# A change to a kernel

A Trainium2 kernel in raw Bass. Each change is traced through the code before it is run; then its result is given, and at the end why.

## The inputs

From the reference program:

~~~python
D_MODEL = 1024
BATCH = 1
SEQ = 512
DEPTH = 1
CHUNK = 64
N_META = 16
Q_BLOCK = 128
HEAD_DIM = 64
N_HEADS_FOX = 8
N_HEADS_SB = 8
WIDTH_FOX = N_HEADS_FOX * HEAD_DIM
WIDTH_SB = N_HEADS_SB * HEAD_DIM
D_FF = 2816
CONV_WIDTH = 3
EPS = 1e-6
SPLIT_SIZES = (WIDTH_FOX, WIDTH_FOX, WIDTH_FOX, N_HEADS_FOX,
               WIDTH_SB, WIDTH_SB, WIDTH_SB, D_MODEL, D_MODEL)
PROJ_WIDTH = sum(SPLIT_SIZES)
SPLIT_POINTS = tuple(sum(SPLIT_SIZES[:i + 1]) for i in range(len(SPLIT_SIZES) - 1))
GRID_W = 64
ATTN_HEADS = 8
ATTN_KV_HEADS = 2
ATTN_HEAD_DIM = 64
ATTN_WIDTH = ATTN_HEADS * ATTN_HEAD_DIM
KV_WIDTH = ATTN_KV_HEADS * ATTN_HEAD_DIM
ROPE_THETA = 10000.0
MLSTM_HEADS = 4
MLSTM_HEAD_DIM = 128
MLSTM_WIDTH = MLSTM_HEADS * MLSTM_HEAD_DIM
MLSTM_CHUNK = 64
CONV_WIDTH_2 = 5
N_GATES = 4 * MLSTM_HEADS
FORGET_BIAS_LO = 3.0
FORGET_BIAS_HI = 6.0
MIX_WIDTH = ATTN_WIDTH + MLSTM_WIDTH
IN_PROJ_WIDTH = ATTN_WIDTH + 2 * KV_WIDTH + 4 * MLSTM_WIDTH + N_GATES
def setup_inputs(seed=0):
    out = dict(first_inputs(seed))
    for name, value in second_inputs(seed + 1).items():
        if name != "x":
            out[name + "_2"] = value
    return out
def setup_inputs(seed=0):
    import zlib
    import numpy as np
    out = dict(_drawn_inputs(seed))
    spreads = {}
    factors = {'conv_b': 3.401,
     'b_ada_2': 2.848,
     'norm_mix_g_2': 8.0,
     'q_norm_g_2': 8.0,
     'k_norm_g_2': 8.0,
     'conv_b_2': 200.0,
     'mlstm_norm_g_2': 32.52,
     'norm_ffn_g_2': 6.052,
     'final_norm_g_2': 22.935}
    for name, (base, spread) in spreads.items():
        noise = np.random.default_rng([zlib.crc32(name.encode()), seed]).standard_normal(out[name].shape)
        drawn = base * np.exp(spread * noise) if base else spread * noise
        out[name] = jnp.asarray(drawn.astype(out[name].dtype))
    for name, factor in factors.items():
        out[name] = (out[name] * factor).astype(out[name].dtype)
    return out
~~~

## The kernel

This version passes the check below. Parts that the changes do not touch are left out, as marked.

~~~python
from contextlib import ExitStack
import numpy as np
import concourse.bass as bass
from concourse import mybir
F = mybir.dt.float32
R = mybir.dt.float32r
ALU = mybir.AluOpType
ACT = mybir.ActivationFunctionType
AX = mybir.AxisListType
P = 128
T1 = 528
Q0 = 12
TQ = T1 - Q0
T2 = 512
# ... lines 15 to 26 left out
CON_PARTS = (("id", 128), ("o1024", 1), ("o128", 1), ("one", 1), ("b_gt", 128), ("b_lt", 128),
             ("b_s", 128), ("b_tos", 128), ("perm", 128), ("b_s32", 32), ("hsel", 2), ("eps", 1),
# ... lines 29 to 34 left out
NCON = _at
# ... lines 36 to 127 left out
NORM_N = (T1, TQ, TQ, T2, T2, T2, T2)
# ... lines 129 to 149 left out
SEMS = (
    "w_hi", "w_lo", "half", "cst", "sq", "sum", "col", "eps", "pow", "spr", "rst", "xs", "xh", "xl",
# ... lines 152 to 162 left out
    "mm_o2", "ev_o2", "o2_s", "mm_w2a", "ev_w2a", "row_t",
# ... lines 164 to 176 left out
def build(nc, W, XT, VECS, CONS, ROPE, OUT):
    with ExitStack() as ctx:
        S = {n: ctx.enter_context(nc.semaphore(n)) for n in SEMS + DMA_SEMS}
# ... lines 180 to 188 left out
        con = sb(ctx, [P, NCON])
# ... lines 190 to 204 left out
        rst = sb(ctx, [P, T1])
# ... lines 206 to 227 left out
        ma = sb(b1, [P, 8, TQ])
        gt = [sb(b1, [P, TQ]) for _ in range(4)]
# ... lines 230 to 234 left out
        acc = [rst[:, 0:512], sq[0][:, 0:512], None, None]
        s_sb.close()
        s_b.close()
        mh = sb(s_m1, [P, 8, TQ], R, side="right")
        ml = sb(s_m1, [P, 8, TQ], R, side="right")
# ... lines 240 to 242 left out
        x2h = sb(s_f, [P, 8, TQ], R)
        x2l = sb(s_f, [P, 8, TQ], R)
        mo = sb(s_f, [P, 8, TQ])
# ... lines 246 to 253 left out
        uc = [sb(s_u, [P, TQ]) for _ in range(2)]
# ... lines 255 to 270 left out
        pm = [sb(b2, [P, T2]) for _ in range(2)] + [rst[:, 0:T2]]
# ... lines 272 to 284 left out
        sig = sb(b2, [P, 4, T2])
# ... lines 286 to 295 left out
        srow = sig[0:2, 0, :]
# ... lines 297 to 301 left out
        cv = [rst[:, 0:T2 + 4], tmp[1][:, 0:T2 + 4]]
        r_sq = [sq[0][:, 0:T2], sq[1][:, 0:T2], sig[:, 1, :]]
# ... lines 304 to 333 left out
        gc = rst[:, 0:T2]
# ... lines 335 to 343 left out
        def bank(b, n, rows=slice(0, P), off=0):
            return psf[rows, 512 * b + off:512 * b + off + n]
# ... lines 346 to 356 left out
        def C(name, rows=P):
            a, b = CON[name]
            return con[0:rows, a:b]
# ... lines 360 to 367 left out
        def norm_acc(i):
            return (tmp[1] if i in (2, 4) else rst)[:, 0:NORM_N[i]]
# ... lines 370 to 377 left out
        def _(sp_):
# ... lines 379 to 404 left out
            sp_.dma_start(con[:, :], CONS).then_inc(S["d_con"], 16)
# ... lines 406 to 431 left out
        def _(po):
            def rstd(i, n):
                po.wait_ge(S["eps"], i + 1)
# ... lines 435 to 454 left out
        def _(pe):
# ... lines 456 to 505 left out
            def norm_sums(i, b, off=0):
                n = NORM_N[i]
                pe.wait_ge(S["sum"], SUM0[i + 1])
                col_stat(norm_acc(i), n, b, True, C("o1024")[:, 0:1], off).then_inc(S["col"], 1)
            def norm_sum_of(i, b, k, off=0):
                n = NORM_N[i]
                pe.wait_ge(S["sq"], 8 * i + k + 1)
                col_stat(sq[k % 2][:, 0:n], n, b, k == 0, C("o1024")[:, 0:1], off).then_inc(S["col"], 1)
            def norm_total(i, b):
                n, ones = NORM_N[i], C("o1024").to_broadcast([P, P])
# ... lines 516 to 524 left out
            def norm_spread(i, b):
                pe.wait_ge(S["pow"], i + 1)
                col_spread(b, NORM_N[i], rcol).then_inc(S["spr"], 2 if i == 4 else 1)
# ... lines 528 to 681 left out
            HQ = (TQ // 2, TQ // 2)
# ... lines 683 to 834 left out
            pe.wait_ge(S["eps"], 2)
# ... lines 836 to 850 left out
            for q in range(2):
# ... lines 852 to 854 left out
                if q == 0:
                    pe.wait_ge(S["pow"], 3)
                    spread_aside(TQ).then_inc(S["spr"], 2)
# ... lines 858 to 917 left out
            pe.wait_ge(S["eps"], 4)
# ... lines 919 to 1012 left out
            def beside_attention(f, part):
                nonlocal w
                if part == 0:
# ... lines 1016 to 1021 left out
                    elif f <= 6:
                        pe.wait_ge(S["ev_o2"], f - 2)
# ... lines 1024 to 1277 left out
                for k in range(4):
                    wh, wl = (x[:, at + 128 * k:at + 128 * k + 128] for x in (wfh, wfl))
                    pe.matmul(out, wh, xh[:, k, :], start=(k == 0 and b in (0, 1)), stop=False, skip_group_check=True)
                    pe.matmul(out, wh, xl[:, k, :], start=False, stop=False, skip_group_check=True)
                    ins = pe.matmul(out, wl, xh[:, k, :], start=False, stop=(k == 3), skip_group_check=True)
                ins.then_inc(S["mm_gu"], 1)
            for f in range(NFAST):
                for b in range(7):
                    fast_product(f, b)
            def free_gu(b):
                if b == 0:
                    pe.wait_ge(S["gu_c"], 2 * NFAST - 2)
                if b == 4:
                    pe.wait_ge(S["gu_c"], 2 * NFAST)
            def turn_out(ks, ts):
                for t in ts:
                    for k in ks:
                        ins = pe.transpose(bank(2 * t + k // 4, 128, off=128 * (k % 4)), xg[:, k, 128 * t:128 * t + 128],
                                           C("id"))
                ins.then_inc(S["spr"], 1)
            def turn_beside(g, c):
                if g == 1 and c == 5:
                    pe.wait_ge(S["xs"], XG0 + 4)
                    turn_out(range(4), (0, 1))
            down(1, "down2", dh2, dl2, free_gu, turn_beside)
            norm_sums(6, 3, 384)
            norm_sum_of(6, 3, 6, 384)
            norm_sum_of(6, 3, 7, 384)
            turn_out(range(4), (2, 3))
            pe.wait_ge(S["xs"], XG0 + 8)
            turn_out(range(4, 8), (0, 2))
            turn_out(range(4, 8), (3,))
# ... lines 1310 to 1316 stand in the diff
                if n >= len(ORDER):
                    return
                width = W_AT[ORDER[n]][1]
                if n >= 2:
                    ac.wait_ge(S[USED[ORDER[n - 2]][0]], USED[ORDER[n - 2]][1])
                ac.wait_ge(S[f"d_w{n % 2}"], 16 * (n // 2 + 1))
                o = W_OFF.get(n, 0)
                ac.activation(whi[:, n % 2, o:o + width], wraw[:, n % 2, 0:width], ACT.Copy).then_inc(S["w_hi"], 1)
            def split_part(n, z):
                if z == 0:
                    ac.wait_ge(S[USED[ORDER[n - 2]][0]], USED[ORDER[n - 2]][1])
                    ac.wait_ge(S[f"d_w{n % 2}"], 16 * (n // 2 + 1))
                ac.activation(part_of(whi, n, z), part_of(wraw, n, z), ACT.Copy).then_inc(S["w_hi"], 1)
            def square(i, k, src, split_src=False):
                n, d = NORM_N[i], DIRECT[i]
                if len(d) == 8:
                    if k >= 2:
                        ac.wait_ge(S["col"], COL0[i] + k - 1)
                elif k == 0:
                    ac.activation(norm_acc(i), src, ACT.Square).then_inc(S["sq"], 1)
                    return
                elif k >= 3 and k - 2 in d:
                    ac.wait_ge(S["col"], COL0[i] + 2 + d.index(k - 2))
                elif k >= 3:
                    ac.wait_ge(S["sum"], SUM0[i] + k - 2)
                out = sq[k % 2][:, 0:n]
                ac.activation(halves(out) if split_src else out, src, ACT.Square).then_inc(S["sq"], 1)
            def eps(i, b, off=0):
                a, z = CON["eps"]
                nc_ = (NORM_N[i] + 127) // 128
                ac.wait_ge(S["col"], COL0[i + 1])
                ac.activation(rcol[:, 0:nc_], bank(b, nc_, off=off), ACT.Identity, bias=con[:, a:z]).then_inc(S["eps"], 1)
# ... lines 1349 to 1355 stand in the diff
            def spread_aside(i):
                n = NORM_N[i]
                ac.wait_ge(S["spr"], i + 1)
                ac.activation(rst[:, 0:512].rearrange("p (b n) -> p b n", b=4), ps[:, 0:4, 264:392], ACT.Copy)
                ac.activation(rst[:, 512:n], bank(3, n - 512, off=392), ACT.Copy).then_inc(S["rst"], 1)
            def apply_norm(a, n, shift, xh, k0=0, k1=8):
                for k in range(k0, k1):
                    ac.wait_ge(S["xs"], XS0[a] + k + 1)
                    if shift is None:
                        ac.activation(xh[:, k, 0:n], tmp[k % 2][:, 0:n], ACT.Copy).then_inc(S["xh"], 1)
                    else:
                        ac.activation(xh[:, k, 0:n], tmp[k % 2][:, 0:n], ACT.Identity, bias=shift(k)).then_inc(S["xh"], 1)
            for k in range(8):
                ac.dma_start(h[:, k, :], XT[k]).then_inc(S[f"d_h{k}"], 16)
            for k in range(8):
                if k % 2 == 0:
                    c = slice(256 * k, 256 * k + 512)
                    ac.wait_ge(S[FIRST_W[k // 2]], 16)
                    ac.activation(whi[:, 0, c], wraw[:, 0, c], ACT.Copy).then_inc(S["w_hi"], 1)
                if k == 0:
                    ac.wait_ge(S["d_vec"], 16)
                ac.wait_ge(S[f"d_h{k}"], 16)
                ac.activation(xuh[:, k, :], h[:, k, :], ACT.Copy, scale=V("g0", k)).then_inc(S["xh"], 1)
            square(0, 0, h[:, 0, :])
            square(0, 1, h[:, 1, :])
            split(1)
            for k in range(2, 8):
                square(0, k, h[:, k, :])
            ac.wait_ge(S["d_con"], 16)
            eps(0, 7, 264)
            spread_aside(0)
            ac.activation(ct[:, :], con[:, 0:T1], ACT.Copy, scale=0.0).then_inc(S["cst"], 1)
# ... lines 1388 to 1401 left out
            def evac_qk(g):
# ... lines 1403 to 1405 left out
                ac.activation(halves(qkb[:, g - 8, :]), pair(2, 264), ACT.Copy, scale=0.125 if g < 12 else 1.0
# ... lines 1407 to 1417 left out
            ac.activation(halves(cf), ps[0:8, 4:6, 0:264], ACT.Identity, bias=V("bf")[0:8, :]).then_inc(S["f_a"], 1)
            ac.preload_act_table_set(EXPLN)
# ... lines 1420 to 1423 left out
            ac.activation(cs, cs, ACT.Exp, scale=-1.0).then_inc(S["f_a"], 1)
            ac.wait_ge(S["f_a"], 3)
            ac.activation(cu, cs, ACT.Ln, bias=1.0).then_inc(S["f_a"], 1)
# ... lines 1427 to 1433 left out
            def fox_exp(n):
# ... lines 1435 to 1438 left out
                if n < 2:
                    ac.activation(b[:, :, :].rearrange("p a n -> p (a n)")[:, 0:T1], bank(4, T1), ACT.Exp,
                                  bias=fxmn[:, n:n + 1], scale=-1.0, accum_out=fxrs[:, n:n + 1]).then_inc(S["fx_ex"], 1)
                else:
                    L = 128 * ((n - 2) % 4) + 128
                    for x in range(2):
                        c = 2 * n + x
                        ac.activation(b[:, x, 0:L], bank(4 + x, L), ACT.Exp, bias=fxmn[:, c:c + 1], scale=-1.0,
# ... lines 1447 to 1453 left out
            def fox_normalise(n):
                L, c = (512, n) if n < 2 else (128 * ((n - 2) % 4) + 128, 2 * n)
                ac.wait_ge(S["fx_ri"], n + 1)
                ac.activation(fxb[n % 2][:, 0, 0:L], fxb[n % 2][:, 0, 0:L], ACT.Copy, scale=fxri[:, c:c + 1]
# ... lines 1458 to 1486 left out
            def sb_sigmoids(n):
# ... lines 1488 to 1497 left out
                ac.activation(dst[1], src, ACT.Sigmoid, scale=-1.0).then_inc(S["k_sg"], 1)
# ... lines 1499 to 1517 left out
            def fill_b(f):
                kind, n = FILL_B[f]
                if kind == "gate":
                    if n >= 4:
                        ac.wait_ge(S["ev_y"] if n < 12 else S["g_sum"], n - 3 if n < 12 else n - 11)
                    ac.wait_ge(S["mm_gate"], n + 1)
                    ac.activation(halves(gt[n % 4][:, :]), pair(0 if f < 20 else (2, 4, 6)[(f - 20) % 3], TQ // 2),
                                  ACT.Sigmoid).then_inc(S["ev_gate"], 1)
                elif n >= 8:
                    ac.wait_ge(S["g_sum"], n - 7)
                    ac.activation(mh[:, n - 8, :], ma[:, n - 8, :], ACT.Copy).then_inc(S["m_hi"], 1)
            for n in range(20):
                if n % 2 == 0:
                    split(AT["ga", 0] + n // 2 + 1)
                if n < 18:
                    sb_sigmoids(n)
                if n < 19:
                    fill_b(n)
                if n >= 2:
                    sb_out(n - 2)
                if 1 <= n <= 18:
                    sb_turned(n - 1)
                if n >= 17:
                    ob_high(n - 17)
            ob_high(3)
            fill_b(19)
            for f in range(20, 32):
                if f % 2 == 0:
                    split(AT["ga", 0] + f // 2 + 1)
                fill_b(f)
            def split_up1():
                n = AT["up", 1]
                ac.wait_ge(S["mm_wout"], 6)
                ac.wait_ge(S[f"d_w{n % 2}"], 16 * (n // 2 + 1))
                ac.activation(u1h, wraw[:, n % 2, 0:CH], ACT.Copy).then_inc(S["w_hi"], 1)
            for c in range(4):
                split(AT["wout", c] + 1)
# ... lines 1555 to 1561 stand in the diff
                    if j % 2:
                        ac.wait_ge(S["mm_wout"], j + 1)
                        ac.activation(halves(mo[:, j, 0:TQ]), pair(2, TQ // 2), ACT.Copy).then_inc(S["ev_wo_a"], 1)
                        ac.wait_ge(S["ev_wo_a"], (j + 1) // 2)
                    else:
                        ac.wait_ge(S["ev_wo_d"], j // 2 + 1)
                    if j < 7:
                        square(1, j, mo[:, j, 0:TQ])
            root(1, 4)
            ac.activation(shr[:, :, 0], modc[:, 0:8], ACT.Copy).then_inc(S["cst"], 1)
            for k in range(8):
                ac.wait_ge(S["rs_b"], k + 1)
                ac.activation(x2h[:, k, :], h[:, k, Q0:T1], ACT.Copy, scale=V("g2", k)).then_inc(S["xh"], 1)
                square(2, k, h[:, k, Q0:T1])
            split(AT["up", 2])
            eps(2, 7, 264)
            spread_aside(2)
            def narrow(d, v, ah, src, made):
                if v >= 4:
                    ac.wait_ge(S["mm_dn"], dn_used(d, v - 4))
                if d == 1 and v < 4:
                    ac.wait_ge(S["mm_gu"], fast_done(NFAST - 1, 2))
                ac.wait_ge(S[made], 22 if v in (2, 3) and d == 0 else v % 22 + 1)
                ac.activation(ah[v % 4][:, :], src[:, v % 22, :], ACT.Copy).then_inc(S["an_hi"], 1)
            for i in range(22):
                if i > 2:
                    split(AT["up", i] + 1)
                if i == 21:
                    narrow(0, 0, dh1, aF, "up_a")
                    narrow(0, 1, dh1, aF, "up_a")
                if i == 1:
                    split(AT["up", 3])
                ac.wait_ge(S["up_u"], 6 * i + 3)
                ac.activation(uu[0][:, :], uu[0][:, :], ACT.Gelu_apprx_tanh).then_inc(S["up_gl"], 1)
            for c in range(22):
                split(AT["down", c] + 1)
                for v in (2 * c + 2, 2 * c + 3):
# ... lines 1599 to 1605 stand in the diff
                            ac.wait_ge(S["mm_dn"], dn_count(0, 0, 10, b))
                            ac.activation(mo[:, b, 0:T2], bank(b, T2), ACT.Copy).then_inc(S["ev_dn_a"], 1)
                            ac.wait_ge(S["ev_dn_a"], (b + 1) // 2)
                        else:
                            ac.wait_ge(S["ev_dn_d"], b // 2 + 1)
                        square(3, b, mo[:, b, 0:T2])
                if c == 21:
                    for b in range(4, 8):
                        ac.wait_ge(S["mm_dn"], dn_count(0, 1, 10, b - 4))
                        square(3, b, bank(b, T2))
                        if b % 2:
                            ac.activation(mo[:, b, 0:T2], bank(b, T2), ACT.Copy).then_inc(S["ev_dn_a"], 1)
            split_part(AT["kq", 0], 0)
            root(3, 0)
            for k in range(8):
                ac.wait_ge(S["rs_b"], 8 + k + 1)
                ac.activation(xmh[:, k, :], X(k), ACT.Copy, scale=gm1[:, k:k + 1]).then_inc(S["xh"], 1)
                square(4, k, X(k))
                if k == 3:
                    split_part(AT["kq", 0], 1)
            eps(4, 7)
            ac.wait_ge(S["mm_q2"], 5)
            ac.activation(srow, bank(5, T2, slice(0, 2)), ACT.Copy).then_inc(S["ev_q2"], 1)
            spread(4, 7)
            ac.wait_ge(S["mm_q2"], 6)
            ac.activation(bcol[:, :], bank(6, 4), ACT.Copy).then_inc(S["ev_q2"], 1)
            def evac_q(n):
                if n == 4:
                    ac.wait_ge(S["mm_q2"], n + 4)
                    ac.activation(qk2[:, QT[n], :], bank(QB[n], T2), ACT.Copy).then_inc(S["ev_q2"], 1)
                    return
                c = (2, 0, 1, 3)[n]
# ... lines 1638 to 1640 left out
                ac.activation(qk2[:, QT[n], :], qk2[:, QT[n], :], ACT.Identity, bias=bcol[:, c:c + 1]).then_inc(S["ev_q2"], 1)
# ... lines 1642 to 1646 left out
            def rope_eps(n):
                a, z = CON["eps"]
                ac.wait_ge(S["r_col"], n + 1)
                ac.activation(rcq[:, 8 * n:8 * n + 8], bank(6, 8, off=8 * n), ACT.Identity, bias=con[:, a:z]
# ... lines 1651 to 1653 left out
                    ac.wait_ge(S["mm_v5"], 5 + t if c == 0 else 10 + 2 * t)
                    ac.activation(v2[:, t, 322 * c:322 * c + 322], bank(t if c == 0 else (13 + t) % 2, 322), ACT.Copy
                                  ).then_inc(S["ev_v5_a"], 1)
            def gqa_exp(u):
                p, t = divmod(u, 4)
                ac.wait_ge(S["gq_mx"], 2 * u + 2)
                for x in range(2):
                    c, r = 2 * u + x, 8 + 8 * p + 2 * t + x
                    if u >= 2:
                        ac.wait_ge(S["gq_tr"], c - 3)
                    ac.activation(gqb[u % 2][:, x, :], bank(score_banks(u) + x, T2), ACT.Exp, bias=gqmn[:, c:c + 1],
                                  scale=rcq[:, r:r + 1], accum_out=gqrs[:, c:c + 1]).then_inc(S["gq_ex"], 1)
            def gqa_turned(u):
                if u >= 2:
                    ac.wait_ge(S["gq_pv"], u - 1)
                ac.wait_ge(S["gq_tr"], 2 * u + 1)
                ac.activation(gqt[u % 2][:, 0, :], bank(6, T2), ACT.Copy).then_inc(S["gq_pa"], 1)
            def gqa_normalise(u):
                ac.wait_ge(S["gq_ri"], u + 1)
                ac.activation(gqb[u % 2][:, 0, :], gqb[u % 2][:, 0, :], ACT.Copy, scale=gqri[:, 2 * u:2 * u + 1]
                              ).then_inc(S["gq_na"], 1)
            def beside_attention(f):
                if f == 0:
                    ac.wait_ge(S["mm_gt"], 1)
                    ac.wait_ge(S["r_col"], 5)
                    ac.wait_ge(S["r_y"], 15)
                    ac.activation(G, bank(0, T2), ACT.Identity, bias=V("gb")).then_inc(S["gt_a"], 1)
                    ac.wait_ge(S["gt_a"], 1)
                    ac.activation(Gt, G, ACT.Abs).then_inc(S["gt_a"], 1)
                    ac.wait_ge(S["gt_a"], 2)
                    ac.activation(Gt, Gt, ACT.Exp, scale=-1.0).then_inc(S["gt_a"], 1)
                    ac.wait_ge(S["gt_a"], 3)
# ... lines 1686 to 1692 stand in the diff
                        ac.wait_ge(S["cv_u"], 5 * j - 5)
                    else:
                        ac.wait_ge(S["cv_z"], 2)
                    ac.wait_ge(S["mm_cv"], j + 1)
                    ac.activation(cv[j % 2][:, 2:2 + T2], bank(f % 2, T2), ACT.Copy).then_inc(S["cv_c"], 1)
                else:
                    evac_v5(1, f - 13)
            def conv_silu(ks):
                for k in ks:
                    ac.wait_ge(S["cv_u"], 5 * k + 5)
                    ac.activation(qkm[:, k, :], qkm[:, k, :], ACT.Silu).then_inc(S["cv_s"], 1)
            def prep(hd, piece):
                if piece < 4:
                    if hd == 1 and piece == 0:
                        ac.wait_ge(S["mm_v5"], 16)
                    if hd >= 2:
                        ac.wait_ge(S["ml_p"], 8 * (hd - 1))
                    ac.wait_ge(S["ml_s"], 4 * hd + piece + 1)
                    ac.activation(S_[hd % 2][:, piece, :], bank(0 if hd else (4, 5, 3, 4)[piece], T2), ACT.Copy,
                                  scale=P ** -0.5).then_inc(S["ev_s"], 1)
                else:
                    e = 2 * hd + piece - 4
                    if e >= 3:
                        ac.wait_ge(S["ml_d"], 4 * e - 8)
                        ac.wait_ge(S["ml_e"], 4 * e - 8)
                    ac.wait_ge(S["ml_b"], e + 1)
                    ac.activation(mb[e % 3][:, :], bank(5 if e == 1 else 2, T2), ACT.Copy, scale=-1.0
                                  ).then_inc(S["ev_b"], 1)
            for n in (0, 1):
                evac_q(n)
                rope_square(n)
            apply_norm(2, T2, lambda k: modc[:, k:k + 1], hnh, 0, 3)
# ... lines 1725 to 1735 left out
            ac.preload_act_table_set(EXPLN)
# ... lines 1737 to 1745 left out
            for u in range(17):
                if u >= 1:
                    beside_attention(u - 1)
                if u == 13:
                    split(gq_split(u))
                if u < 15:
                    gqa_exp(u + 1)
                if gq_split(u) is not None and u != 13:
                    split(gq_split(u))
                if u == 2:
                    for d in range(2):
                        ac.activation(mrow[d][:, :], con[:, 0:T2], ACT.Copy, scale=0.0).then_inc(S["mr_hi"], 1)
                if u == 6:
                    for d in range(2):
                        ac.wait_ge(S["row_t"], 4 * d + 3)
                        ac.wait_ge(S["mr_hi"], 2)
                        ac.activation(mrow[d][0:4, :], rowt[3 * d + 1][:, :], ACT.Copy).then_inc(S["mr_hi"], 1)
                if u < 16:
                    gqa_turned(u)
                if u < 15:
                    gqa_normalise(u + 1)
                if u >= 4 and u % 4 == 0:
                    p = u // 4 - 1
                    ac.wait_ge(S["gq_pv"], 4 * p + 4)
                    ac.activation(yah[:, p, :], bank(7, T2), ACT.Copy).then_inc(S["o_hi"], 1)
                if u == 8:
                    ac.wait_ge(S["gt_d"], 6)
                    ac.wait_ge(S["mr_lo"], 2)
                    ac.activation(ncol[:, :].rearrange("p (d h i) -> p d i h", d=2, h=4),
                                  bank(1, 32, off=32).rearrange("p (d i h) -> p d i h", d=2, h=4), ACT.Exp, scale=-1.0
                                  ).then_inc(S["gt_a"], 5)
                if u == 14:
# ... lines 1778 to 1783 stand in the diff
                    split(AT["wo2a", 0])
                if u == 16:
                    beside_attention(16)
            def weigh(u):
                hd, d, q, i = units[u]
                a0, a1 = span(d, i)
                x, m = pm[u % 3], mb[(2 * hd + d) % 3]
                r0, r1 = (a0 + 128, a1) if d == 0 else (a0, a1 - 128)
                if u >= 3:
                    ac.wait_ge(S["ml_n"], u - 2)
                if u % 4 == 0:
                    ac.wait_ge(S["ev_b"], 2 * hd + d + 1)
                if r0 < r1:
                    c = 16 * d + 4 * i + hd
                    ac.activation(x[:, r0 - a0:r1 - a0], m[:, r0:r1], ACT.Exp, bias=gcol[:, c:c + 1])
                ac.wait_ge(S["ml_d"], u + 1)
                ac.activation(x[:, 128 * i - a0:128 * i - a0 + 128], dg[u % 2][:, :], ACT.Exp).then_inc(S["ml_e"], 1)
            def tail(hd, phase):
                if phase == 0:
                    ac.wait_ge(S["tl_h"], 5 * hd + 3)
                    ac.activation(rb[1][:, :], hm[hd % 2][:, :], ACT.Square).then_inc(S["tl_sq"], 1)
                if phase == 1:
                    a, z = CON["eps"]
                    ac.wait_ge(S["tl_h"], 5 * hd + 4)
                    ac.activation(scol[:, 0:4], scol[:, 0:4], ACT.Identity, bias=con[:, a:z], scale=1 / 128
                                  ).then_inc(S["tl_q"], 1)
                if phase == 6:
                    ac.wait_ge(S["tl_y"], hd + 1)
                    ac.activation(yh[:, hd, :], rb[0][:, :], ACT.Copy).then_inc(S["y_hi"], 1)
            def beside():
                for c in range(4):
                    split(AT["wo2a", c] + 1)
# ... lines 1816 to 1839 left out
            def input_high(j):
# ... lines 1841 to 1845 left out
                ac.activation(xfh[:, j, :], X(j), ACT.Copy, scale=gm2[:, j:j + 1]).then_inc(S["xh"], 1)
# ... lines 1847 to 1858 left out
            eps(5, 7)
# ... lines 1860 to 1863 left out
            for k in range(8):
                s_ = modc[:, 24 + k:25 + k]
                ac.wait_ge(S["xs"], XS0[3] + k + 1)
                if k < 4:
                    ac.activation(b11h[:, k, :], z11[:, k, :], ACT.Identity, bias=s_)
                    ac.activation(b12h[:, k, :], z12[:, k, :], ACT.Identity, bias=s_).then_inc(S["xh"], 1)
                else:
                    ac.activation(b2xh[:, k - 4, :], z_[:, k, :], ACT.Identity, bias=s_).then_inc(S["xh"], 1)
# ... lines 1872 to 1898 left out
            ac.activation(gs[0], gs[0], ACT.Silu, bias=fcol[:, 0:1]).then_inc(S["gu_s"], 1)
# ... lines 1900 to 1938 left out
            for c in range(22):
# ... lines 1940 to 1943 left out
                if c % 11 == 10:
                    for m in range(4):
# ... lines 1946 to 1948 left out
                        ac.activation(xg[:, b, :], X(b), ACT.Copy, scale=V("fg", b)).then_inc(S["xs"], 1)
            eps(6, 3, 384)
            ac.wait_ge(S["an_lo"], 88)
            ac.wait_ge(S["pow"], 7)
            for t in range(4):
                ac.wait_ge(S["spr"], TURNED[2 * t])
                ac.activation(aG[:, 2 * t, :], bank(2 * t, 512), ACT.Copy, scale=rcol[:, t:t + 1]).then_inc(S["ev_dn_a"], 1)
        @block.vector
        def _(dv):
# ... lines 1958 to 1965 left out
            def add(i, k):
                n = NORM_N[i]
# ... lines 1968 to 1975 left out
            def norm_tiles(a, norm, n, src, gain, shift, xh, xl, k0=0, k1=8):
# ... lines 1977 to 1985 left out
                dv.wait_ge(S["rst"], norm + 1)
                for k in range(k0, k1):
                    if k >= 2:
                        dv.wait_ge(S["xl"], XH0[a] + k - 1)
                    dv.scalar_tensor_tensor(out=tmp[k % 2][:, 0:n], in0=src(k), scalar=gain(k), in1=rst[:, 0:n],
# ... lines 1991 to 2009 left out
            def evac_qk(g):
                dv.wait_ge(S["mm_qk"], g + 1)
                if g < 8:
                    dv.scalar_tensor_tensor(out=halves(qka[:, g, :]), in0=pair((2, 0, 4, 6)[g % 4], 264),
                                            scalar=-0.125 if g < 4 else 1.0, in1=halves(rst[:, :]), op0=ALU.mult,
# ... lines 2015 to 2026 left out
            dv.wait_ge(S["rst"], 1)
# ... lines 2028 to 2059 left out
            def fox_normalise(n):
# ... lines 2061 to 2063 left out
                dv.reciprocal(fxri[:, c:c + k], fxrs[:, c:c + k]).then_inc(S["fx_ri"], 1)
# ... lines 2065 to 2153 left out
            def fill_b(f):
                kind, n = FILL_B[f]
                if kind == "y":
                    k, g, src = n % 8, gt[n % 4], pair(0 if f < 20 else (2, 4, 6)[(f - 20) % 3], TQ // 2)
# ... lines 2158 to 2175 left out
                    ada(ada_to(n, 18)[0])
                fill_b(n)
                if n < 18:
                    for a in ada_to(n, 18)[1:]:
                        ada(a)
                if 1 <= n <= 18:
                    sb_turned(n - 1)
                if n >= 17:
                    ob_low(n - 17)
            ob_low(3)
            dv.wait_ge(S["ev_gate"], 12)
            modulation(0, 24, 1, 400, 6)
            dv.wait_ge(S["mod"], 1)
            dv.scalar_tensor_tensor(out=gm1[:, :], in0=modc[:, 8:16], scalar=1.0, in1=V("nm", 0, 8), op0=ALU.add,
                                    op1=ALU.mult).then_inc(S["mod"], 1)
            for f in range(20, 32):
                if f % 2 == 0:
                    split(AT["ga", 0] + f // 2 + 1)
                fill_b(f)
            for c in range(4):
                split(AT["wout", c] + 1)
                for i in range(2):
                    j = 2 * c + i
                    if j % 2 == 0:
                        dv.wait_ge(S["mm_wout"], j + 1)
                        dv.tensor_copy(halves(mo[:, j, 0:TQ]), pair(0, TQ // 2)).then_inc(S["ev_wo_d"], 1)
                    if j >= 2:
                        add(1, j - 1)
            n = AT["up", 1]
            dv.wait_ge(S["w_hi"], split_count(n))
            dv.tensor_tensor(u1l, wraw[:, n % 2, 0:CH], u1h.bitcast(F), ALU.subtract).then_inc(S["w_lo"], 1)
            def x2_low(k):
# ... lines 2208 to 2215 stand in the diff
                                        op0=ALU.mult, op1=ALU.mult).then_inc(S["rs_a"], 1)
                if k == 1:
                    x2_low(0)
                dv.wait_ge(S["rs_a"], k + 1)
                dv.tensor_tensor(h[:, k, Q0:T1], h[:, k, Q0:T1], mo[:, k, :], ALU.add).then_inc(S["rs_b"], 1)
                if k >= 2:
                    x2_low(k - 1)
                if 2 <= k <= 6:
                    add(2, k - 1)
            x2_low(7)
            split(AT["up", 2])
            dv.wait_ge(S["cst"], 10)
            dv.tensor_tensor(shr[:, :, 1], modc[:, 0:8], shr[:, :, 0].bitcast(F), ALU.subtract).then_inc(S["cst"], 1)
            def narrow(d, v, ah, al, src):
                dv.wait_ge(S["an_hi"], 44 * d + v + 1)
                dv.tensor_tensor(al[v % 4][:, :], src[:, v % 22, :], ah[v % 4][:, :].bitcast(F), ALU.subtract
                                 ).then_inc(S["an_lo"], 1)
            dv.wait_ge(S["rst"], 3)
            for j in range(44):
                i, part = j // 2, j % 2
                u, c, col = uu[part], uc[part], i + 22 * part
                if j == 2:
                    split(AT["up", 3])
                if part == 0 and i > 2:
                    split(AT["up", i] + 1)
                if j == 42:
                    narrow(0, 0, dh1, dl1, aF)
                    narrow(0, 1, dh1, dl1, aF)
                if j >= 2:
                    dv.wait_ge(S["up_u"], 3 * j - 3)
                dv.wait_ge(S["mm_up"], j + 1)
                if j == 36:
                    modulation(24, 32, 1, 400, 8)
                dv.tensor_tensor(halves(c[:, :]), pair(2 * (j % 4), TQ // 2), halves(rst[:, 0:TQ]), ALU.mult
# ... lines 2250 to 2253 left out
                dv.tensor_scalar(u[:, :], c[:, 4:TQ], V("cw", 3 * col + 2), V("cb", col), ALU.mult, ALU.add
                                 ).then_inc(S["up_u"], 1)
                dv.wait_ge(S["up_u"], 3 * j + 1)
                dv.scalar_tensor_tensor(out=u[:, :], in0=c[:, 3:TQ - 1], scalar=V("cw", 3 * col + 1), in1=u[:, :],
                                        op0=ALU.mult, op1=ALU.add).then_inc(S["up_u"], 1)
                dv.wait_ge(S["up_u"], 3 * j + 2)
                dv.scalar_tensor_tensor(out=u[:, :], in0=c[:, 2:TQ - 2], scalar=V("cw", 3 * col), in1=u[:, :],
                                        op0=ALU.mult, op1=ALU.add).then_inc(S["up_u"], 1)
                if part == 1:
                    for a in ADA_UP[i]:
                        ada(a)
                    dv.wait_ge(S["up_u"], 3 * j + 3)
                    dv.wait_ge(S["up_gl"], i + 1)
                    dv.tensor_tensor(aF[:, i, :], uu[0][:, :], u[:, :], ALU.mult).then_inc(S["up_a"], 1)
            for c in range(22):
                split(AT["down", c] + 1)
                for v in (2 * c + 2, 2 * c + 3):
                    if v < 44:
                        narrow(0, v, dh1, dl1, aF)
                for a in ADA_DOWN[c]:
                    ada(a)
                if c == 10:
                    modulation(32, 40, 7, 0, 10)
                if c == 21:
                    modulation(40, 48, 0, 0, 12)
                    dv.wait_ge(S["mod"], 5)
                    dv.scalar_tensor_tensor(out=gm2[:, :], in0=modc[:, 32:40], scalar=1.0, in1=V("nf", 0, 8), op0=ALU.add,
                                            op1=ALU.mult).then_inc(S["mod"], 1)
                if c == 10:
                    for b in range(4):
                        if b % 2 == 0:
                            dv.wait_ge(S["mm_dn"], dn_count(0, 0, 10, b))
                            dv.tensor_copy(mo[:, b, 0:T2], bank(b, T2)).then_inc(S["ev_dn_d"], 1)
                        if b >= 2:
                            add(3, b - 1)
            for b in range(3, 7):
                add(3, b)
            for b in (4, 6):
                dv.tensor_copy(mo[:, b, 0:T2], bank(b, T2)).then_inc(S["ev_dn_d"], 1)
            split_part(AT["kq", 0], 0)
            def xm_low(k):
# ... lines 2295 to 2302 stand in the diff
                                        op0=ALU.mult, op1=ALU.mult).then_inc(S["rs_a"], 1)
                if k == 1:
                    xm_low(0)
                dv.wait_ge(S["rs_a"], 9 + k)
                dv.tensor_tensor(X(k), X(k), mo[:, k, 0:T2], ALU.add).then_inc(S["rs_b"], 1)
                if k >= 2:
                    xm_low(k - 1)
                if 2 <= k <= 4:
                    add(4, k - 1)
            xm_low(7)
            split_part(AT["kq", 0], 1)
            def evac_q(n):
                dv.wait_ge(S["mm_q2"], (4, 2, 3, 7)[n])
                dv.tensor_tensor(qk2[:, QT[n], :], bank(QB[n], T2), rst[:, 0:T2], ALU.mult).then_inc(S["r_x"], 1)
            def hn_tiles(k0, k1):
                norm_tiles(2, 4, T2, X, lambda k: gm1[:, k:k + 1], lambda k: modc[:, k:k + 1], hnh, hnl, k0, k1)
            dv.wait_ge(S["rst"], 5)
            evac_q(0)
            evac_q(1)
            hn_tiles(0, 3)
            split(AT["q3", 0])
            hn_tiles(3, 8)
            dv.wait_ge(S["xl"], 40)
            dv.wait_ge(S["d_rope"], 16)
            def rope_tile(n):
                x, at, g = qk2[:, QT[n], :], 0 if n == 0 else 2, "kg" if n == 0 else "qg"
                dv.wait_ge(S["r_pm"], n + 1)
                dv.scalar_tensor_tensor(out=r_rs[n % 2], in0=bank(7, T2), scalar=V(g, 1), in1=rope[:, at + 1, :],
                                        op0=ALU.mult, op1=ALU.mult).then_inc(S["r_y"], 1)
                dv.scalar_tensor_tensor(out=x, in0=x, scalar=V(g), in1=rope[:, at, :], op0=ALU.mult, op1=ALU.mult
                                        ).then_inc(S["r_y"], 1)
                dv.wait_ge(S["r_y"], 3 * n + 2)
# ... lines 2335 to 2391 left out
            def gqa_normalise(u):
                dv.wait_ge(S["gq_ex"], 2 * u + 2)
                dv.reciprocal(gqri[:, 2 * u:2 * u + 2], gqrs[:, 2 * u:2 * u + 2]).then_inc(S["gq_ri"], 1)
# ... lines 2395 to 2402 left out
            dv.wait_ge(S["r_y"], 3)
            dv.tensor_tensor(qk2[:, 4, :], qk2[:, 4, :], bank(4, T2), ALU.mult).then_inc(S["r_x"], 1)
            dv.wait_ge(S["r_x"], 5)
            dv.tensor_copy(qk2[0:64, 5, :], qk2[64:128, 4, :]).then_inc(S["r_dup"], 1)
            dv.tensor_copy(qk2[64:128, 5, :], qk2[0:64, 4, :]).then_inc(S["r_dup"], 1)
            rope_tile(1)
            split(AT["v5", 1])
            rope_tile(2)
            gqa_most(0)
            split(AT["gt2", 0])
            rope_tile(3)
            evac_v5(0, 0)
            rope_tile(4)
            gqa_normalise(0)
            evac_v5(0, 2)
            for u in range(17):
                if u < 15:
                    gqa_most(u + 1)
                if gq_split(u) is not None:
                    split(gq_split(u))
                if 1 <= u <= 5:
                    gate_rows(u - 1)
                if u == 5:
                    dv.wait_ge(S["r_y"], 15)
                    for i in range(2):
                        dv.memset(cv[i], 0.0).then_inc(S["cv_z"], 1)
                if 6 <= u <= 13:
                    evac_conv(u - 6)
                if 14 <= u:
                    evac_v5(1, u - 14)
                if u < 15:
                    gqa_normalise(u + 1)
# ... lines 2435 to 2440 stand in the diff
                    dv.wait_ge(S["o_hi"], 7 + p)
                    dv.tensor_tensor(yal[:, p, :], bank(7, T2), yah[:, p, :].bitcast(F), ALU.subtract
                                     ).then_inc(S["o_lo"], 1)
                if u == 7:
                    for d in range(2):
                        dv.wait_ge(S["mr_hi"], 3 + d)
                        dv.tensor_tensor(mrow[d][32:36, :], rowt[3 * d + 1][:, :], mrow[d][0:4, :].bitcast(F), ALU.subtract
                                         ).then_inc(S["mr_lo"], 1)
# ... lines 2449 to 2460 stand in the diff
            dv.wait_ge(S["ev_v5_d"], 4)
            dv.memset(v2[:, :, 256:644:129], 1.0).then_inc(S["ev_v5_d"], 1)
            def weigh(u):
                hd, d, q, i = units[u]
                if u >= 2:
                    dv.wait_ge(S["ml_e"], u - 1)
                dv.wait_ge(S["ev_b"], 2 * hd + d + 1)
                c = 16 * d + 4 * i + hd
                dv.scalar_tensor_tensor(out=dg[u % 2][:, :], in0=mb[(2 * hd + d) % 3][:, 128 * i:128 * i + 128],
                                        scalar=gcol[:, c:c + 1], in1=C("b_gt") if d == 0 else C("b_lt"), op0=ALU.add,
                                        op1=ALU.add).then_inc(S["ml_d"], 1)
            def weighed(u):
                hd, d, q, i = units[u]
                a0, a1 = span(d, i)
                x = pm[u % 3][:, 0:a1 - a0]
                dv.wait_ge(S["ev_s"], 4 * hd + i + 1)
                dv.wait_ge(S["ml_e"], u + 1)
                dv.tensor_tensor(x, x, S_[hd % 2][:, i, a0:a1], ALU.mult).then_inc(S["ml_p"], 1)
            def divide(g):
                hd, d = divmod(g, 2)
                o, c = heads_of(g), dcol[d][:, 0:4]
                den, n = o[:, :, :, 128:129], four(ncol[:, 16 * d + 4 * hd:16 * d + 4 * hd + 4])
                if g == 0:
                    dv.wait_ge(S["gt_a"], 5)
                dv.wait_ge(S["ml_n"], 4 * g + 4)
                dv.scalar_tensor_tensor(out=four(c), in0=den, scalar=-1.0, in1=n, op0=ALU.mult, op1=ALU.max
                                        ).then_inc(S["tl_d"], 1)
                dv.wait_ge(S["tl_d"], 3 * g + 1)
                dv.tensor_tensor(four(c), four(c), den, ALU.max).then_inc(S["tl_d"], 1)
                dv.wait_ge(S["tl_d"], 3 * g + 2)
                dv.reciprocal(c, c).then_inc(S["tl_d"], 1)
                dv.wait_ge(S["tl_d"], 3 * g + 3)
# ... lines 2493 to 2504 left out
            def tail(hd, phase):
# ... lines 2506 to 2514 left out
                if phase == 5:
                    dv.wait_ge(S["tl_tr"], hd + 1)
                    dv.wait_ge(S["o2_s"], 8)
                    dv.scalar_tensor_tensor(out=rb[0][:, :], in0=bank(7, T2), scalar=V("mg", hd), in1=sig[:, hd, :],
# ... lines 2519 to 2599 left out
            dv.wait_ge(S["rst"], 6)
            for k in range(8):
                dv.scalar_tensor_tensor(out=z_[:, k, :], in0=X(k), scalar=gm2[:, k:k + 1], in1=rst[:, 0:T2], op0=ALU.mult,
# ... lines 2603 to 2663 left out
            for i in range(2):
                dv.tensor_tensor(gs[i], bank(1 + i, T2), rst[:, 0:T2], ALU.mult).then_inc(S["rs_a"], 1)
# ... lines 2666 to 2801 left out
def constants():
# ... lines 2803 to 2824 left out
    put("eps", np.full((128, 1), 1e-6))
# ... lines 2826 to 2855 left out
~~~

## The check

Each version is built for the chip and then run in the instruction-level simulator with its race detector on. The run must end, and the outputs must be finite and agree with the reference within bounds. A version can fail by a data race, a semaphore race, a deadlock, NaN or inf, wrong values, a read of memory that it has not written, or a refusal by the build. The simulator fills memory that was never written with NaN and refuses most reads of bytes that still belong to an earlier tile. The race detector takes semaphore waits and drains, with what follows from them, as order. Queue order serves between TensorE's matmuls and transposes, except in the row-tile case below; on another engine it does not order a compute instruction's write after an earlier compute instruction's read, whatever the distance. It also counts as data races, when nothing orders them, two engines on one PSUM bank and 32-partition quadrant, reads included; two matmuls from different row tiles of one tiling mode into one bank and quadrant; and two Pool instructions in which different Q7 cores both read or both write the same 16 partitions, the cores being counted from each operand's start partition. A wait on an engine's compute instruction covers its earlier compute instructions. Most reads of SBUF or PSUM bytes last written under another tensor's name are refused, padding included.

## Change 1, to the kernel above

~~~diff
--- before.py
+++ after.py
@@ -1310,7 +1310,6 @@
             pe.wait_ge(S["eps"], 7)
             turn_out(range(4, 8), (1,))
         EXPLN = "natural_log_exp_and_others"
-        ROOT = "sqrt_and_others"
         @block.scalar
         def _(ac):
             def split(n):
@@ -1349,7 +1348,9 @@
             def root(i, b):
                 a, z = CON["eps"]
                 ac.wait_ge(S["col"], COL0[i + 1])
-                ac.activation(rst[:, 0:NORM_N[i]], bank(b, NORM_N[i]), ACT.Sqrt, bias=con[:, a:z]).then_inc(S["eps"], 1)
+                ac.activation(rst[:, 0:NORM_N[i]], bank(b, NORM_N[i]), ACT.Ln, bias=con[:, a:z]).then_inc(S["eps"], 1)
+                ac.wait_ge(S["eps"], i + 1)
+                ac.activation(rst[:, 0:NORM_N[i]], rst[:, 0:NORM_N[i]], ACT.Exp, scale=-0.5).then_inc(S["rst"], 1)
             def spread(i, b):
                 ac.wait_ge(S["spr"], i + 1)
                 ac.activation(rst[:, 0:NORM_N[i]], bank(b, NORM_N[i]), ACT.Copy).then_inc(S["rst"], 1)
@@ -1555,7 +1556,7 @@
                 for i in range(2):
                     j = 2 * c + i
                     if j == 7:
-                        ac.preload_act_table_set(ROOT)
+                        ac.preload_act_table_set(EXPLN)
                         split_up1()
                         ac.wait_ge(S["mm_wout"], j + 1)
                         square(1, j, pair(2, TQ // 2), True)
@@ -1599,7 +1600,7 @@
                     if v < 44:
                         narrow(0, v, dh1, aF, "up_a")
                 if c == 20:
-                    ac.preload_act_table_set(ROOT)
+                    ac.preload_act_table_set(EXPLN)
                 if c == 10:
                     for b in range(4):
                         if b % 2:
@@ -1686,7 +1687,7 @@
                     ac.activation(Gu, Gt, ACT.Ln, bias=1.0).then_inc(S["gt_a"], 1)
                 elif f <= 4:
                     ac.wait_ge(S["mm_o2"], f)
-                    ac.activation(sig[:, f - 1, :], bank(f % 2, T2), ACT.Exp, scale=-1.0).then_inc(S["ev_o2"], 1)
+                    ac.activation(sig[:, f - 1, :], bank(f % 2, T2), ACT.Copy).then_inc(S["ev_o2"], 1)
                 elif f <= 12:
                     j = f - 5
                     if j >= 2:
@@ -1778,6 +1779,9 @@
                     conv_silu((0, 4, 1, 5))
                 if u == 15:
                     conv_silu((2, 6, 3, 7))
+                    for k in range(4):
+                        ac.wait_ge(S["ev_o2"], k + 1)
+                        ac.activation(sig[:, k, :], sig[:, k, :], ACT.Tanh, scale=0.5).then_inc(S["o2_s"], 1)
                     ac.preload_act_table_set(EXPLN)
                     prep(0, 0)
                     prep(0, 1)
@@ -2208,8 +2212,6 @@
                 dv.wait_ge(S["xh"], 17 + k)
                 dv.scalar_tensor_tensor(out=x2l[:, k, :], in0=h[:, k, Q0:T1], scalar=V("g2", k),
                                         in1=x2h[:, k, :].bitcast(F), op0=ALU.mult, op1=ALU.subtract).then_inc(S["xl"], 1)
-            dv.wait_ge(S["eps"], 2)
-            dv.reciprocal(rst[:, 0:TQ], rst[:, 0:TQ]).then_inc(S["rst"], 1)
             dv.wait_ge(S["rst"], 2)
             for k in range(8):
                 dv.scalar_tensor_tensor(out=mo[:, k, :], in0=mo[:, k, :], scalar=V("g1", k), in1=rst[:, 0:TQ],
@@ -2295,8 +2297,6 @@
                 dv.wait_ge(S["xh"], 25 + k)
                 dv.scalar_tensor_tensor(out=xml[:, k, :], in0=X(k), scalar=gm1[:, k:k + 1], in1=xmh[:, k, :].bitcast(F),
                                         op0=ALU.mult, op1=ALU.subtract).then_inc(S["xl"], 1)
-            dv.wait_ge(S["eps"], 4)
-            dv.reciprocal(rst[:, 0:T2], rst[:, 0:T2]).then_inc(S["rst"], 1)
             dv.wait_ge(S["rst"], 4)
             for k in range(8):
                 dv.scalar_tensor_tensor(out=mo[:, k, 0:T2], in0=mo[:, k, 0:T2], scalar=V("g3", k), in1=rst[:, 0:T2],
@@ -2435,6 +2435,9 @@
                 if u < 16:
                     gqa_turned(u)
                 if u == 16:
+                    dv.wait_ge(S["o2_s"], 4)
+                    for k in range(4):
+                        dv.tensor_scalar(sig[:, k, :], sig[:, k, :], 0.5, 0.5, ALU.mult, ALU.add).then_inc(S["o2_s"], 1)
                     split(AT["wo2a", 0])
                 if u >= 4 and u % 4 == 0:
                     p = u // 4 - 1
@@ -2449,12 +2452,6 @@
                 if u == 8:
                     dv.wait_ge(S["mm_gt"], 2)
                     dv.tensor_copy(gcol[:, :], bank(1, 32)).then_inc(S["gt_d"], 6)
-                if 3 <= u <= 6:
-                    e = sig[:, u - 3, :]
-                    dv.wait_ge(S["ev_o2"], u - 2)
-                    dv.tensor_scalar(e, e, 1.0, None, ALU.add).then_inc(S["o2_s"], 1)
-                    dv.wait_ge(S["o2_s"], 2 * u - 5)
-                    dv.reciprocal(e, e).then_inc(S["o2_s"], 1)
             dv.wait_ge(S["gt_d"], 6)
             dv.wait_ge(S["mm_v5"], 16)
             dv.wait_ge(S["ev_v5_a"], 4)
~~~

### Trace

**Step 1. The hunks.**
- The name `ROOT` goes.
- `root(i, b)`: Sqrt into `rst` with `eps` becomes Ln into `rst` with `eps`, a wait on `eps` >= i+1, then Exp with scale -0.5 in place with `rst`.
- Two preloads (j == 7 and c == 20) change from `ROOT` to `EXPLN`.
- `beside_attention` f = 1..4: Exp(-x) from bank f%2 into `sig[:, f-1]` becomes a plain Copy, still with `ev_o2`.
- ACT at u == 15: four waits on `ev_o2`, four Tanh(0.5x) in place on `sig`, each `o2_s` +1.
- DVE loses two `eps` waits and two reciprocals that incremented `rst` (norms 1 and 3).
- DVE at u == 16: a wait on `o2_s` >= 4, then four `tensor_scalar` on `sig`, each `o2_s` +1.
- DVE at u = 3..6 loses the add/reciprocal block with its `ev_o2` and `o2_s` waits.

**Step 2. Count of `rst` and `eps`.** In the printed lines `rst` is incremented by spread_aside(0), root(1), spread_aside(2), root(3), spread(4): 1, 2, 3, 4, 5. The DVE waits shown are 1, 2, 3, 5 and `rst` >= 4 before the second residual loop; all match. `eps` is incremented once per norm: eps(0) gives 1, Ln of root(1) gives 2, eps(2) 3, Ln of root(3) 4. So `ac.wait_ge(S["eps"], i + 1)` asks for 2 and 4, which only the Ln just issued can supply. The Exp's in-place read after write is closed by that line.

**Step 3. Is the PSUM bank released too early?** PE waits `eps` >= 2 and >= 4 at 834 and 917. The only PSUM read in `root` is the Ln, and `eps` fires at its completion. The Exp touches SBUF alone. Banks 4-5 for n = 516 and bank 0 for n = 512 are as released before.

**Step 4. Values.** Ln(bank + eps) then exp(-0.5·) is the reciprocal square root of the mean square plus 1e-6, what Sqrt and reciprocal gave. The argument is at least about 1e-6, so Ln stays finite. The Trainium skill, on activation LUTs, gives measured exp error up to 165 ULP, about 2e-5 relative; Sqrt carried a measured 58 ULP. The bounds are not printed, but a 1e-5 scale error on a normalised branch is small. The same page states that `natural_log_exp_and_others` holds both functions and that Copy-like fillers are in every set. The only printed users of `ROOT` were the two changed preloads; unprinted ACT lines cannot be checked.

**Step 5. What did the removed reciprocal's own wait cover?** Formerly `rst` >= 2 was met by a DVE instruction, which covered all earlier DVE work. Now it is met by ACT.
- Norm 1: ACT waited `col`, PE waited `sum`, so DVE work through add(1, 6) is covered (the `norm_total` lines are left out, but `col` must follow the last sum for the accumulator). After it stands only the `u1l` subtraction, which writes `u1l` and reads `wraw` and `u1h`; the loop's first writes are `mo` and `h`. No overlap. Odd `mo` tiles, including 7, are written by ACT before the Exp, hence covered.
- Norm 3: after add(3, 6) come `dv.tensor_copy(mo[:, b, 0:T2], ...)` for b = 4, 6 and split_part. These are no longer covered at the loop's start. Does k = 4 then read `mo[:, 4]` unordered? Trip k = 0 reads `mo[:, 0]` only, and increments `rs_a` to 9; `dv.wait_ge(S["rs_a"], 9 + k)` then waits 9 on DVE's own instruction, which covers the copies. By k = 4 four such waits have passed. `mo[:, 0]` itself was copied at c == 10, ahead of add(3, 1), so it is covered through the sums. `xm_low(0)` comes at k == 1, after the wait for 9.

**Step 6. WAR on `rst`.** The Exp overwrites what Ln wrote. Earlier readers and writers (PE's column sums, DVE adds) are closed for Ln by `col` >= COL0[i+1]. DVE reads of the result end before `rs_b` 8, which ACT waits on in its k loop before spread_aside(2) or spread(4).

**Step 7. Count of `o2_s`.** Before: 2 per tile, 8, all on DVE. Now ACT supplies 1..4, DVE waits 4, then supplies 5..8. Tail phase 5 waits 8 and gets it. Can DVE's increments satisfy its own wait for 4? They stand after it, so no. A semaphore race is excluded here.

**Step 8. Data in `sig`.** f = 1: bank 1 to sig 0; f = 2: bank 0 to sig 1; f = 4: bank 0 to sig 3. PE's reuse wait `ev_o2` >= f-2 is fed by the Copy as it was by the Exp. At u == 15, k = 0 waits `ev_o2` 1, k = 3 waits 4: all issued at ACT u = 2..5. Tanh then writes in place; DVE reads after `o2_s` 4, which covers all four. 0.5·tanh(x/2)+0.5 is sigmoid(x), equal to 1/(1+exp(-x)). All are fp32 SBUF operands, legal on both engines. The aliases `srow` and `r_sq[2]` belong to the phase before the Copy's write, whose time did not move; the printed code shows no other writer between u = 6 and 16.

**Step 9. Deadlock?** DVE at u == 16 waits for ACT's u == 15. ACT reaches Tanh after evac_v5(1, 1), gqa_turned(15) and conv_silu, which waits `cv_u` up to 40, made by DVE at u = 6..13. Tanh stands before prep(0, 0) and the `wo2a` split, so nothing from DVE's u == 16 is needed. The chain runs one way.

**Step 10. Coverage lost at u = 3..6.** The old `o2_s` waits were self-waits covering all prior DVE work. Which later write needed that? The memset of `cv` (`rst`, `tmp[1]`) at u == 5 follows `dv.wait_ge(S["r_y"], 15)`, DVE's own last rope increment, which covers the earlier `rst` and `tmp` reads. evac_conv reads `cv` after ACT's copy, and ACT waits `cv_z` 2, so DVE through the memset is ordered if it waits `cv_c`; its lines are left out. `mrow` at u == 7 waits `mr_hi` 3 and 4, after ACT's zeroing. `gcol` at u == 8 is a distinct target. gate_rows(2..4) has lines left out; its first two trips ran with no such wait before them. The gqa buffers run at u = 7..15 without one as well.

**Step 11. Table loads.** Silu and EXPLN functions differ in set. The skill says the back end puts a load before each activation that needs one, so a change of set costs a switch, not a value.

**Step 12. Weighing.** No fault is found in the printed lines. The riskiest access is DVE's read of `mo[:, 4]` and `mo[:, 6]` now that the reciprocal's self-wait is gone; `dv.wait_ge(S["rs_a"], 9 + k)` closes it. What remains is coverage in unprinted gate_rows and evac_conv, which would show as a data race. The forecast is a pass.

Verdict before the run: it passes the check (chance of passing: 80 in 100).

### Result

The version passed the check.

## Why change 1 passed

A near version failed with a semaphore race:

~~~text
SemaphoreRace: DVE (I-16515) waits for semaphore $206 o2_s >= 2, which can be met by Activation (I-13327) (incremented it to 2) and also by DVE (I-16513) (incremented it to 5): on hardware the wait may pass after either.
~~~

From that version to this one:

~~~diff
--- before.py
+++ after.py
@@ -2436,6 +2436,6 @@
                     gqa_turned(u)
                 if u == 16:
+                    dv.wait_ge(S["o2_s"], 4)
                     for k in range(4):
-                        dv.wait_ge(S["o2_s"], k + 1)
                         dv.tensor_scalar(sig[:, k, :], sig[:, k, :], 0.5, 0.5, ALU.mult, ALU.add).then_inc(S["o2_s"], 1)
                     split(AT["wo2a", 0])
~~~

`o2_s` is now counted by two engines. ACT's four Tanh instructions in `sig` each add 1 and DVE's four `tensor_scalar` each add 1, so a DVE wait means "Tanh done" only while no DVE increment can take the place of a Tanh's in the count. `dv.wait_ge(S["o2_s"], 4)` stands ahead of the loop. Before it only ACT can have incremented, so 4 is reached only by the fourth Tanh, and all four tiles are ready. The later wait for 8 needs all eight increments, so it is unambiguous too.

The near version put `dv.wait_ge(S["o2_s"], k + 1)` inside the loop. At k = 1 DVE waits for 2 after its own first `tensor_scalar` has been issued. The message names that wait (I-16515), Activation's increment to 2 (I-13327) and DVE's own increment (I-16513, to 5 in that run). By the counts, one Tanh plus DVE's first increment also makes 2, so DVE could read `sig[:, 1, :]` before its Tanh is done; that order was not run.

The deciding rule, which the message applies, is this: a wait must not be satisfiable by an increment that it did not count, unless that increment is ordered after the wait or after the increments that the wait counted. The earlier kernel had only DVE increment `o2_s`, and DVE waited on `ev_o2` for ACT's data, which protected it there.

On a chip. No chip run of this version is shown, and a pass in the simulator leaves that open.

The trace in hindsight. The forecast was right. Step 7 decided it: DVE's increments stand after its wait for 4, so only ACT can supply that value.

Step 10 miscounts in "gate_rows(2..4)" and "its first two trips ran with no such wait". The removed block stood at the end of trips u = 3..6, and `gate_rows(u - 1)` runs earlier in a trip, so the first three calls (0, 1, 2) ran before it and only calls 3 and 4 came after it. Step 6 is false in one number: before `spread(4)` ACT waits for `rs_b` up to 16, not 8. Step 2 leaves out the printed `dv.wait_ge(S["rst"], 6)`, and the PE waits of step 3 stand at lines 835 and 918.

Step 10 on `gate_rows` and `evac_conv`, step 5 on `norm_total` and step 8 on the other users of `sig` rested on left-out lines; the pass settles these for the checker. Step 11's claim that Silu and the EXPLN functions differ in set was a guess about cost.

To carry over. When a change lets a second engine increment a semaphore that the waiting engine also increments, check for each wait that every increment it does not count is ordered after the wait or after the increments it counts. A per-trip wait in a loop that itself increments the semaphore needs that count for the second trip.
